# A change to a kernel

A Trainium2 kernel in raw Bass. Each change is traced through the code before it is run; then its result is given, and at the end why.

## The inputs

From the reference program:

~~~python
D_MODEL = 1024
BATCH = 1
SEQ = 2048
DEPTH = 1
DEC_BATCH = 8
DEC_SEQ = 8
PAST_LEN = 8192
PAGE_SIZE = 128
N_HEADS = 8
N_KV_HEADS = 2
HEAD_DIM = 64
GQA_GROUP = N_HEADS // N_KV_HEADS
N_IDX_HEADS = 8
D_IDX = 64
TOPK_MAX = 256
HGRN_HEADS = 4
HGRN_DK = 128
HGRN_DV = 128
HGRN_CHUNK = 64
NUM_BUCKETS = 32
MAX_EXACT = 16
MAX_DISTANCE = 128
ATTN_WIDTH = N_HEADS * HEAD_DIM
HGRN_WIDTH = HGRN_HEADS * HGRN_DV
MIX_WIDTH = ATTN_WIDTH + HGRN_WIDTH
D_FF = 4 * D_MODEL
QUERY_BLOCK = 128
EPS = 1e-6
kernel_name = "hymba_dsa_hgrn2_sandwich_step"
_drawn_inputs = setup_inputs
def setup_inputs(seed: int = 0) -> dict:
    key = jax.random.key(seed)
    ks = jax.random.split(key, 24)
    n_pages = PAST_LEN // PAGE_SIZE
    used = DEC_BATCH * n_pages
    n_phys = used + max(1, used // 4)
    proj = sum(_split_sizes())
    def nrm(k, shape, scale=1.0):
        return jax.random.normal(k, shape, dtype=jnp.float32) * scale
    def gain(k, shape):
        return 1.0 + nrm(k, shape, 0.02)
    page_table = jax.random.permutation(ks[0], n_phys)[:used].reshape(DEC_BATCH, n_pages).astype(jnp.int32)
    return {
        "x_prompt": nrm(ks[1], (BATCH, SEQ, D_MODEL)),
        "x_sample": nrm(ks[2], (DEC_BATCH, DEC_SEQ, D_MODEL)),
        "cache_k": nrm(ks[3], (DEPTH, n_phys, PAGE_SIZE, N_KV_HEADS, HEAD_DIM)),
        "cache_v": nrm(ks[4], (DEPTH, n_phys, PAGE_SIZE, N_KV_HEADS, HEAD_DIM)),
        "cache_idx_k": nrm(ks[5], (DEPTH, n_phys, PAGE_SIZE, D_IDX)),
        "state_hgrn": nrm(ks[6], (DEPTH, DEC_BATCH, HGRN_HEADS, HGRN_DK, HGRN_DV), 0.5),
        "page_table": page_table,
        "rel_bias": nrm(ks[7], (NUM_BUCKETS, N_HEADS), 0.5),
        "hgrn_lb_logits": nrm(ks[8], (DEPTH + 1, HGRN_HEADS * HGRN_DK)),
        "norm_pre_mix": gain(ks[9], (DEPTH, D_MODEL)),
        "norm_post_mix": gain(ks[10], (DEPTH, D_MODEL)),
        "norm_pre_mlp": gain(ks[11], (DEPTH, D_MODEL)),
        "norm_post_mlp": gain(ks[12], (DEPTH, D_MODEL)),
        "w_in": nrm(ks[13], (DEPTH, D_MODEL, proj), D_MODEL ** -0.5),
        "w_out": nrm(ks[14], (DEPTH, MIX_WIDTH, D_MODEL), MIX_WIDTH ** -0.5),
        "hgrn_out_norm": gain(ks[15], (DEPTH, HGRN_WIDTH)),
        "w_up": nrm(ks[16], (DEPTH, D_MODEL, D_FF), D_MODEL ** -0.5),
        "w_down": nrm(ks[17], (DEPTH, D_FF, D_MODEL), D_FF ** -0.5),
    }
def setup_inputs(seed=0):
    import zlib
    import numpy as np
    out = dict(_drawn_inputs(seed))
    spreads = {}
    factors = {'norm_post_mix': 10.737,
     'norm_pre_mlp': 37.81,
     'norm_post_mlp': 61.421,
     'hgrn_out_norm': 10.901,
     'rel_bias': 3.639,
     'cache_k': 3.232}
    for name, (base, spread) in spreads.items():
        noise = np.random.default_rng([zlib.crc32(name.encode()), seed]).standard_normal(out[name].shape)
        drawn = base * np.exp(spread * noise) if base else spread * noise
        out[name] = __import__('jax').numpy.asarray(drawn.astype(out[name].dtype))
    for name, factor in factors.items():
        out[name] = (out[name] * factor).astype(out[name].dtype)
    return out
~~~

## The kernel

This version passes the check below. Parts that the changes do not touch are left out, as marked.

~~~python
import math
from contextlib import ExitStack
import numpy as np
import concourse.bass as bass
from concourse import mybir
F32 = mybir.dt.float32
F32R = mybir.dt.float32r
BF16 = mybir.dt.bfloat16
I32 = mybir.dt.int32
ALU = mybir.AluOpType
ACT = mybir.ActivationFunctionType
AX = mybir.AxisListType
D = 1024
T = 2048
NS, TS = 8, 8
TA = T + NS * TS
P = 128
KD = D // P
HEADS, KVH, DH = 8, 2, 64
GROUP = HEADS // KVH
# ... lines 21 to 38 left out
class Chain:
    def __init__(self, eng, sem, base=0):
        self.eng, self.sem, self.base, self.n = eng, sem, base, 0
    def __call__(self, ins):
        self.n += 1
        ins.then_inc(self.sem, 1)
        self.eng.wait_ge(self.sem, self.base + self.n)
# ... lines 46 to 50 left out
    def sem(name):
        return nc.alloc_semaphore(name)
# ... lines 53 to 56 left out
def projections(nc, io, sc):
    RAW = 3
    CW = 2 * ST
    KV = 328
    SR = NS * TS
# ... lines 62 to 67 left out
    with ExitStack() as ctx:
        sb, ps, sem = memory(nc, ctx)
# ... lines 70 to 72 left out
        aT, aT_s = sb("hT", [P, 2, 2, KD, ST], F32R), sb("hT_sample", [P, 2, KD, SR], F32R)
# ... lines 74 to 96 left out
        w_in = [sem(f"a_w{b}") for b in range(RAW)]
# ... lines 98 to 116 left out
        loads, loaded = [0] * RAW, []
# ... lines 118 to 126 left out
        def wait_unit(eng, i, kind, n):
            if n < 3:
                eng.wait_ge(u_done, 3 * (NK * i + KINDS.index(kind)) + n + 1)
            else:
                eng.wait_ge(w_used, unit(i, kind, 3) + 1)
        def wait_sample(eng, kind):
            eng.wait_ge(s_done, KINDS.index(kind) + 1)
        def flat(a):
            return a.rearrange("p c t -> p (c t)")
        with nc.Block() as block:
            @block.sync
            def _(sp):
                cols = io["w_in"][0].rearrange("(k p) c -> p k c", p=P)
                def load(g):
                    b, kind, kk = g % RAW, KINDS[g % PER // 4], g % 4
                    own = slice(2 * kk, 2 * kk + 2)
                    if kind == "kv":
                        dst = raw[:, b, 0:2 * KV].rearrange("p (k c) -> p k c", k=2)
                        sp.dma_start(dst[:, :, 0:256], cols[:, own, C_K:C_K + 256]).then_inc(w_in[b], 16)
                        sp.dma_start(dst[:, :, 256:KV], cols[:, own, C_KI:C_KI + 72]).then_inc(w_in[b], 16)
# ... lines 147 to 152 left out
                    else:
                        c0 = {"rq": C_RQ, "rf": C_RF, "qi": C_QI, "ri": C_RI, "rg": C_RG}[kind]
                        sp.dma_start(raw[:, b, :].rearrange("p (k c) -> p k c", k=2), cols[:, own, c0:c0 + ST]).then_inc(w_in[b], 16)
# ... lines 156 to 162 left out
                def store(i, p):
                    tok = slice(i * ST, (i + 1) * ST)
                    def rows(t):
                        return slice(i * ST + t * P, i * ST + (t + 1) * P)
# ... lines 167 to 195 left out
                def store_sample(p):
                    own = slice(T, TA)
# ... lines 198 to 258 left out
            def _(act):
                act.preload_act_table_set("natural_log_exp_and_others")
                def hi(g):
                    if g < ALL:
                        act.wait_ge(w_in[g % RAW], loaded[g])
# ... lines 264 to 266 left out
                        act.activation(w2[:, g % 2, 0, 0:w], raw[:, g % RAW, 0:w], ACT.Copy).then_inc(hi_rdy, 1)
# ... lines 268 to 305 left out
                def sample(p):
                    def rows(kind, b, n):
                        wait_sample(act, kind)
                        if n >= 2:
                            act.wait_ge(sT_ps, n - 1)
                        act.activation(zrow[:, b, :], acc[0:SR, bank_s(kind), :], ACT.Copy).then_inc(zrow_rdy, 1)
# ... lines 312 to 387 left out
            def _(dve):
# ... lines 389 to 403 left out
                def rows(i):
                    dve.wait_ge(rs_done, 2 * i + 2)
                    newton(stat[:, 3, :], stat[:, 1, :], stat[:, 2, :])
                    for t in range(4):
                        dve.tensor_scalar(xt[:, t, :], xt[:, t, :], stat[:, 3, t:t + 1], None, ALU.mult).then_inc(h_rdy, 1)
# ... lines 409 to 555 left out
            def _(pe):
# ... lines 557 to 590 left out
                for i in range(NST):
                    h = aT[:, i % 2, :, :, :]
                    for p in range(PER):
# ... lines 594 to 598 left out
                        for n in range(4):
# ... lines 600 to 604 left out
                            for k2 in range(2):
                                k = 2 * kk + k2
                                first, last = k == 0, k == KD - 1
# ... lines 608 to 658 left out
def recurrence_prompt(nc, io, sc, gidx, gkv, ahead):
    NCH = T // P
    ORDER = [6, 5, 0, 1, 2, 3, 4]
    SLOTS = LEVELS - 1
    SUBS = 2 * (LEVELS - 1)
    with ExitStack() as ctx:
        sb, ps, sem = memory(nc, ctx)
# ... lines 666 to 679 left out
        S = sb("state", [P, RH, P])
# ... lines 681 to 696 left out
        x_zero, x_pages, x_base, x_idx, x_ld, x_rows = (sem("r_x_" + n) for n in ("zero", "pages", "base", "idx", "ld", "rows"))
# ... lines 698 to 717 left out
        with nc.Block() as block:
# ... lines 719 to 791 left out
            def _(act):
# ... lines 793 to 810 left out
                def body(g, j, par):
# ... lines 812 to 819 left out
                    H = P // 2
# ... lines 821 to 847 left out
            def _(dve):
# ... lines 849 to 851 left out
                pages, odd, base = (ahead[n] for n in ("pages", "odd_half", "base"))
                dve.wait_ge(x_pages, 32)
                dve.tensor_scalar(base[:, 0, :], pages[:, :], 16.0, odd[:, 0:1], ALU.mult, ALU.add).then_inc(x_base, 1)
                dve.tensor_scalar(base[:, 1, :], pages[:, :], 8.0, odd[:, 1:2], ALU.mult, ALU.add).then_inc(x_base, 1)
# ... lines 856 to 986 left out
NT = T // P
FIRST = TOPK // P
SEARCHED = list(range(FIRST, NT))
NSRCH = len(SEARCHED)
WIDTH = [(i + 1) * P for i in range(NT)]
# ... lines 992 to 1034 left out
def load_index_queries(eng, sc, qr, n, done):
    i, b = SEARCHED[n], n % 2
    for half in range(2):
        src = sc["qiT"][:, 64 * half:64 * half + 64, i * P:(i + 1) * P].rearrange("b p t -> p b t")
        for r in range(0, P, 64):
            eng.dma_start(qr[r:r + 64, b, half:IH:2, :], src).then_inc(done, 16)
def score_prompt_and_search_sample(nc, io, sc, score, score_s, keep, first):
    UNITS = [(i, c, w, h) for i in SEARCHED for c, w in ([(0, WIDTH[i])] if WIDTH[i] <= 2 * ST else [(0, 2 * ST), (2 * ST, WIDTH[i] - 2 * ST)])
# ... lines 1043 to 1045 left out
        sb, ps, sem = memory(nc, ctx)
# ... lines 1047 to 1197 left out
def mark_prompt_and_recur_sample(nc, io, sc, score, keep):
# ... lines 1199 to 1203 left out
    with ExitStack() as ctx:
        sb, ps, sem = memory(nc, ctx)
# ... lines 1206 to 1235 left out
        TILES = SEARCHED[1:] + SEARCHED[:1]
# ... lines 1237 to 1449 left out
FPAIRS = FF // P // 2
def attend_prompt(nc, io, sc):
    PAIRS = [(i, n) for i in range(NT) for n in range(KVH)]
    UNITS = [(i, GROUP * n + g) for i, n in PAIRS for g in range(GROUP)]
    with ExitStack() as ctx:
        sb, ps, sem = memory(nc, ctx)
# ... lines 1456 to 1513 left out
        with nc.Block() as block:
# ... lines 1515 to 1548 left out
            def _(pool):
# ... lines 1550 to 1560 left out
                def weight_sums(c):
# ... lines 1562 to 1564 left out
                    if c < FPAIRS:
                        t = t.rearrange("p (o b d) -> p o b d", o=2, b=2)
                        b11, b12, b21, b22 = (t[:, o, b, :] for o in range(2) for b in range(2))
                        t1, t2, t3, t4 = (out[:, s, :] for s in range(4))
                        pool.tensor_tensor(t1, b12, b11, ALU.subtract).then_inc(sums_rdy, 1)
                        pool.tensor_tensor(t3, b22, b12, ALU.subtract).then_inc(sums_rdy, 1)
# ... lines 1571 to 1580 left out
                    if c < FPAIRS:
                        pool.tensor_tensor(t2, b22, t1, ALU.subtract).then_inc(sums_rdy, 1)
                        pool.wait_ge(sums_rdy, 4 * c + 3)
                        pool.tensor_tensor(t4, t2, b21, ALU.subtract).then_inc(sums_rdy, 1)
# ... lines 1585 to 1743 left out
            def _(dve):
# ... lines 1745 to 1775 left out
                def invert(p):
                    i, n = PAIRS[p]
                    hs = slice(GROUP * n, GROUP * (n + 1))
                    dve.wait_ge(p_rdy, GROUP * (p + 1))
                    dve.reciprocal(rec[:, i % 2, hs], rs[:, i % 2, hs]).then_inc(rec_rdy, 1)
                def finish(p):
                    i, n = PAIRS[p]
                    hs = slice(GROUP * n, GROUP * (n + 1))
# ... lines 1784 to 1820 left out
def index_sample(nc, io, sc, score, gidx, first, ahead):
    NG, NB = 64, 3
    with ExitStack() as ctx:
        sb, ps, sem = memory(nc, ctx)
# ... lines 1825 to 1987 left out
def mark_sample(nc, io, score, bad, keep):
    NX, Y = NR // 2, 4
    NG = NX // Y
    with ExitStack() as ctx:
        sb, ps, sem = memory(nc, ctx)
# ... lines 1993 to 1995 left out
        before, own = sb("y_before", [P, NG, P]), sb("y_own", [P, 2, Y * P])
# ... lines 1997 to 2005 left out
        own_rdy, rank_mm, t_rdy, bad_rdy = (sem("y_" + n) for n in ("own", "rank", "t", "bad"))
# ... lines 2007 to 2084 left out
def attend_sample_and_search_prompt(nc, io, sc, bad, gkv, score, keep):
# ... lines 2086 to 2090 left out
    with ExitStack() as ctx:
        sb, ps, sem = memory(nc, ctx)
# ... lines 2093 to 2143 left out
        with nc.Block() as block:
# ... lines 2145 to 2169 left out
            def _(pool):
                ksrc = io["cache_k"][0].rearrange("a (c r) n d -> (a c) (r n d)", c=8)
                vsrc = io["cache_v"][0].rearrange("a (c r) n d -> (a c) (r n d)", c=8)
                def place(g):
                    return g // (2 * LASTP), g // 2 % LASTP, g % 2
# ... lines 2175 to 2294 left out
            def _(act):
# ... lines 2296 to 2311 left out
                def copy(e, rows=P, w=ST):
# ... lines 2313 to 2315 left out
                    act.activation(turned[0:rows, e % TB, 0:w], tz[0:rows, e % TB, 0:w], ACT.Copy).then_inc(t_rdy, 1)
# ... lines 2317 to 2341 left out
            def _(dve):
# ... lines 2343 to 2385 left out
                def sums(pair):
# ... lines 2387 to 2429 left out
SR = NS * TS
HALVES, QUADS = 2, KD // 2
ORDER_OF_PRODUCTS = ("P1", "P2", "P6", "P5", "P7", "P3", "P4")
NPROD = len(ORDER_OF_PRODUCTS)
P1, P2, P6, P5, P7, P3, P4 = range(NPROD)
# ... lines 2435 to 2446 left out
def output_and_mlp(nc, io, sc):
    TILES = NT + 1
    LOAD, STAGE = 3, 3
    SAMPLE = 0
    RAW, SLOTS, AHEAD, UP_BANKS = 12, NPROD, 5, 8
    UNITS = [(h, f) for h in range(HALVES) for f in range(FPAIRS)]
    NU = len(UNITS)
    PIECES = []
    for h, f in UNITS:
        for i in range(NPROD):
            if f == 0:
                PIECES += [("x", h, i, q) for q in range(QUADS)]
            PIECES.append(("w", h, i, f))
    READY_AT = [n + 1 for n, piece in enumerate(PIECES) if piece[0] == "w"]
    EVICTED = {P2: 1, P6: 2, P5: 5, P7: 4, P3: 6, P4: 7}
    C12 = NPROD
    ORDER = (P6, P7, P4, P1, P5, P2, P3)
    ROWS_OF, HALF_K = 8, FPAIRS // 2
    STEPS = [(i, kk, r) for i in ORDER for kk in range(2) for r in range(ROWS_OF)]
    PHASES = 2 * NPROD
    BANKS, A_RAW, A_PARTS, B_RAW, S_RAW, S_PARTS = 6, 3, 2, 4, 3, 2
# ... lines 2468 to 2473 left out
    with ExitStack() as ctx:
        _, _, sem = memory(nc, ctx)
        def shared(name, shape):
            with ExitStack() as place:
                return memory(nc, place)[0](name, shape)
        with ExitStack() as world:
# ... lines 2480 to 2483 left out
            mr = sb("mix_in", [P, LOAD, D])
            aT = sb("mix_T", [P, 2, 2, KD, P], F32R)
            wo = sb("w_out_parts", [P, KD, 2, D], F32R)
            zs, xn, gpm = sb("product_rows", [P, 2, D]), sb("x_in", [P, LOAD, D]), sb("gain_post_mix", [P, D])
            hr, hT = sb("normed_rows", [P, 2, D]), sb("normed_T", [P, 2, KD, ST])
            sums = sb("x_sums", [P, 2, 4, QUADS * P])
            junk = sb("squares_out", [P, D], BF16)
            gain, ident, st = sb("gain_pre_mlp", [P, KD]), sb("identO", [P, P]), sb("stats_out", [P, 4, 2 * TILES])
            acc, tm, th = ps("out_acc", [P, 2, 2, ST]), ps("mix_turned", [P, 2 * ST]), ps("rows_turned", [P, 2 * ST])
        with ExitStack() as world:
            sb, ps, _ = memory(nc, world)
            raw = sb("up_raw", [P, RAW, ST])
            wp = sb("w_up_parts", [P, SLOTS, 2, ST], F32R)
            s1, u2, u4, u3 = (sb(n, [P, ST]) for n in ("first_product", "sum_two", "sum_four", "sum_three"))
            X_first = sb("x_parts_first", [P, 4, 2, QUADS, ST], F32R)
            H_even = sb("hidden_even", [P, NPROD + 1, ST])
            X_fifth = sb("x_parts_fifth", [P, 1, 2, QUADS, ST], F32R)
            X_last = sb("x_parts_last", [P, 2, 2, QUADS, ST], F32R)
            H_odd = sb("hidden_odd", [P, NPROD + 1, ST])
            uacc = ps("up_acc", [P, UP_BANKS, ST])
        with ExitStack() as world:
            sb, ps, _ = memory(nc, world)
            C = sb("down_sums", [P, ROWS_OF, 4, ST])
            braw, araw = sb("down_raw", [P, B_RAW, ST]), sb("hidden_raw", [P, A_RAW, D])
            B0 = sb("w_down_parts_even", [P, HALF_K, 2, ST], F32R)
            ap = sb("hidden_parts", [P, A_PARTS, 2, D], F32R)
            gpl = shared("gain_post_mlp", [P, D])
            xs = sb("x_parts_s", [P, KD, 2, SR], F32R)
            x1 = shared("x1_rows", [P, 2, D])
            sraw, sp_ = sb("sample_raw", [P, S_RAW, ST]), sb("sample_w_parts", [P, S_PARTS, 2, ST], F32R)
            hs = sb("hidden_parts_s", [P, 2 * FPAIRS, 2, SR], F32R)
# ... lines 2515 to 2517 left out
            B1 = sb("w_down_parts_odd", [P, HALF_K, 2, ST], F32R)
# ... lines 2519 to 2523 left out
        wo_in, mix_in, x_in = ([sem(f"o_{n}{b}") for b in range(LOAD)] for n in ("wo", "mix", "x"))
        wo_hi, wo_lo = sem("o_wo_hi"), sem("o_wo_lo")
        mix_ps, mix_hi, mix_lo = sem("o_mix_ps"), sem("o_mix_hi"), sem("o_mix_lo")
# ... lines 2527 to 2533 stand in the diff
        s1_rdy, ev, urelu_rdy, hid_rdy, hsum_rdy = sem("u_s1"), sem("u_ev"), sem("u_relu"), sem("u_hid"), sem("u_sum")
        hs_out = [sem(f"u_out{b}") for b in range(2)]
        a_in, b_in = [sem(f"d_a{b}") for b in range(A_RAW)], [sem(f"d_b{b}") for b in range(B_RAW)]
# ... lines 2537 to 2543 left out
        s_down, z1_rdy, z_rows, folded, s_rows = (sem("d_s_" + n) for n in ("down", "z1", "z_rows", "folded", "rows"))
        d_sq, d_ms, d_rt, d_chain, d_scaled, y_rdy, y_out = (sem("d_" + n) for n in ("sq", "ms", "rt", "chain", "scaled", "y", "y_out"))
        flat = lambda a: a.rearrange("b s d -> (b s) d")
        def rows(n):
            return SR if n == SAMPLE else P
        def tokens(n):
            return slice(T, TA) if n == SAMPLE else slice((n - 1) * P, n * P)
        def place(n):
            t = n - 1
            return t // 8, t // 4 % 2, t % 4
        def summed(n):
            h, a, r = place(n)
            return 4 * h + (r + 1 if a else 0)
        def quads(a, odd):
            return a.rearrange("p (q o) t -> p q o t", o=2)[:, :, odd, :]
        def X(i):
            return X_first[:, i, :, :, :] if i < 4 else X_fifth[:, 0, :, :, :] if i == 4 else X_last[:, i - 5, :, :, :]
        def H(u):
            return H_odd if u % 2 else H_even
        def product(h, f, i):
            return (FPAIRS * h + f) * NPROD + i
        def up_bank(n):
            return uacc[:, (n + 2) % UP_BANKS, :]
        def wait_x_stored(eng, h):
            eng.wait_ge(plain_out[0], 16 * 2 * 4 * (h + 1))
# ... lines 2569 to 2574 stand in the diff
            return dacc[:, (s + 2) % BANKS, :]
        def sample_pieces(s):
            x, of = s - SAMPLE_FROM, SAMPLE_TO - SAMPLE_FROM
            return range(NPIECE * x // of, NPIECE * (x + 1) // of) if 0 <= x < of else range(0)
# ... lines 2579 to 2597 left out
        def tokens_of(row):
            if row == "sample":
                return slice(T, TA)
            r, second = row
            t = (8 * (r // 4) + 4 * second + r % 4) * P
            return slice(t, t + P)
# ... lines 2604 to 2608 left out
        LAST_UP = NPROD * NU - 1
        with nc.Block() as block:
            @block.sync
            def _(sp):
                by_pair = io["w_up"][0].rearrange("(q o p) (f b c) -> p o q f b c", p=P, o=2, b=2, c=P)
                down = io["w_down"][0].rearrange("(f o p) (c d) -> p o f c d", o=2, p=P, c=2)
                def load(n):
                    b, pt_ = n % LOAD, rows(n)
                    if n >= LOAD:
                        sp.wait_ge(mix_ps, n - LOAD + 1)
                        sp.wait_ge(x1_out[b], 16 * (n // LOAD))
                        sp.wait_ge(hr_rdy, n - LOAD + 1)
# ... lines 2621 to 2626 stand in the diff
                    sp.dma_start(wraw[:, k % STAGE, :], io["w_out"][0, k * P:(k + 1) * P, :]).then_inc(wo_in[k % STAGE], 16)
                def load_up(g):
                    if g >= RAW:
                        sp.wait_ge(lo_rdy, g - RAW + 1)
                    dst = raw[:, g % RAW, :]
                    kind, h, i, x = PIECES[g]
                    if kind == "x":
                        if i == 0 and x == 0:
                            wait_x_stored(sp, h)
                        sp.dma_start(dst, sc["xc"][h, i, :, x, :]).then_inc(raw_in[g % RAW], 16)
                    elif i in (P1, P2, P4):
                        o, b = {P1: (0, 0), P2: (1, 0), P4: (1, 1)}[i]
# ... lines 2639 to 2651 stand in the diff
                    if m >= B_RAW:
                        sp.wait_ge(b_lo, m - B_RAW + 1)
                    if i in DOWN_PLAIN:
                        o, c = DOWN_PLAIN[i]
                        src = down[:, o, kp, c, :]
                    else:
                        src = sc["wt"][DOWN_SUMS[i], kp, :, :]
                    sp.dma_start(braw[:, m % B_RAW, :], src).then_inc(b_in[m % B_RAW], 16)
# ... lines 2660 to 2669 left out
                sp.dma_start(gpm[:, :], io["norm_post_mix"].to_broadcast([P, D])).then_inc(gpm_in, 16)
                sp.dma_start(gain[:, :], io["norm_pre_mlp"].rearrange("o (k p) -> p (o k)", p=P),
                             allow_slow_non_contiguous=True).then_inc(gain_in, 16)
                for k in range(STAGE, KD):
# ... lines 2674 to 2706 stand in the diff
                    if HALF_K + s < HALF_K * PHASES:
                        load_b(HALF_K + s)
                    for y in sample_pieces(s):
                        if loaded_w < NPIECE:
                            load_w(loaded_w)
                            loaded_w += 1
                    if s == SAMPLE_TO:
                        sp.wait_ge(w_used, NPIECE)
# ... lines 2715 to 2723 stand in the diff
                    pool.wait_ge(hT_rdy, n + 1)
                    for i, (block_of, odd) in X_PLAIN.items():
                        if block_of == a:
                            pool.dma_start(sc["xc"][h, i, :, :, own], quads(hT[:, a, :, own], odd)).then_inc(plain_out[a], 16)
# ... lines 2728 to 2744 stand in the diff
                            .then_inc(xsum_out[m % 2], 16)
                def hidden_sums(u):
                    z = H(u)
                    a11, a12, a21, a22 = z[:, P1, :], z[:, P2, :], z[:, C12, :], z[:, P4, :]
                    pool.wait_ge(hid_rdy, 4 * u + 3)
                    if u >= 2:
                        pool.wait_ge(hs_out[u % 2], 16 * NPROD * (u // 2))
                    pool.tensor_tensor(z[:, P5, :], a21, a22, ALU.add).then_inc(hsum_rdy, 1)
                    pool.tensor_tensor(z[:, P7, :], a11, a21, ALU.subtract).then_inc(hsum_rdy, 1)
                    pool.wait_ge(hsum_rdy, 4 * u + 1)
                    pool.tensor_tensor(z[:, P6, :], z[:, P5, :], a11, ALU.subtract).then_inc(hsum_rdy, 1)
# ... lines 2756 to 2761 stand in the diff
                        pool.wait_ge(a_lo, s - A_RAW + 1)
                    if r % 4 == 0:
                        for b in range(2):
                            pool.wait_ge(hs_out[b], 16 * NPROD * (FPAIRS * (r // 4) + HALF_K * (kk + 1)) // 2)
                    pool.dma_start(araw[:, s % A_RAW, :], sc["hs"][i, r, :, HALF_K * kk:HALF_K * (kk + 1), :].rearrange("p k t -> p (k t)"))\
                        .then_inc(a_in[s % A_RAW], 16)
                def load_x1(k):
# ... lines 2769 to 2772 left out
                    pool.dma_start(x1[0:rows_of(NORMS[k])[0], k % 2, :], sc["x1"][tokens_of(NORMS[k]), :]).then_inc(x1_in[k % 2], 16)
                def store(k):
                    pool.wait_ge(y_rdy, k + 1)
                    dst = flat(io["y_sample"]) if NORMS[k] == "sample" else flat(io["y_prompt"])[tokens_of(NORMS[k]), :]
# ... lines 2777 to 2793 stand in the diff
                        load_a(s + A_RAW)
                    if s == step_no(P1, 1, 0):
                        load_x1(0)
# ... lines 2797 to 2806 left out
            def _(act):
                def mix_high(n):
# ... lines 2809 to 2811 left out
                    w = rows(n)
                    act.activation(aT[:, n % 2, 0, :, 0:w], tm[:, :].rearrange("p (k t) -> p k t", k=KD)[:, :, 0:w], ACT.Copy).then_inc(mix_hi, 1)
                def square(n, norm, src):
                    c, pt_ = 2 * n + norm, rows(n)
                    act.activation(junk[0:pt_, :], src, ACT.Square, accum_out=st[0:pt_, 0, c:c + 1]).then_inc(o_sq, 1)
                    act.wait_ge(o_sq, c + 1)
                def root(n, norm):
                    c, pt_ = 2 * n + norm, rows(n)
                    act.wait_ge(o_ms, c + 1)
                    act.activation(st[0:pt_, 2, c:c + 1], st[0:pt_, 1, c:c + 1], ACT.Sqrt).then_inc(o_rt, 1)
                def up_high(g):
                    kind, h, i, x = PIECES[g]
                    act.wait_ge(raw_in[g % RAW], 16 * (g // RAW + 1))
                    if kind == "x":
# ... lines 2826 to 2833 stand in the diff
                            act.wait_ge(plain_out[0], 16 * 2 * NT // 2)
                            act.wait_ge(plain_out[1], 16 * NT // 2)
                        act.activation(X(i)[:, 0, x, :], raw[:, g % RAW, :], ACT.Copy).then_inc(hi_rdy, 1)
                    else:
                        n = product(h, x, i)
                        if n >= SLOTS:
                            act.wait_ge(mm_done, n - SLOTS + 1)
                        act.activation(wp[:, n % SLOTS, 0, :], raw[:, g % RAW, :], ACT.Copy).then_inc(hi_rdy, 1)
                def first_out(u):
                    n = NPROD * u
                    act.wait_ge(mm_done, n + 1)
                    if u:
                        act.wait_ge(ev, NPROD * (u - 1) + 2)
                    act.activation(s1[:, :], up_bank(n), ACT.Copy).then_inc(s1_rdy, 1)
                def square_hidden(u, c):
                    x = H(u)[:, (P1, P4, C12, P2)[c], :]
                    act.wait_ge(ev, NPROD * u + (1, 5, 6, 7)[c])
                    act.activation(x, x, ACT.Relu).then_inc(urelu_rdy, 1)
                    act.wait_ge(urelu_rdy, 4 * u + c + 1)
                    act.activation(x, x, ACT.Square).then_inc(hid_rdy, 1)
                def a_high(s):
                    act.wait_ge(a_in[s % A_RAW], 16 * (s // A_RAW + 1))
                    if s >= A_PARTS:
                        act.wait_ge(done, s - A_PARTS + 1)
                    act.activation(ap[:, s % A_PARTS, 0, :], araw[:, s % A_RAW, :], ACT.Copy).then_inc(a_hi, 1)
                def b_high(m):
                    ph, j = divmod(m, HALF_K)
                    act.wait_ge(b_in[m % B_RAW], 16 * (m // B_RAW + 1))
                    if ph == 0:
                        act.wait_ge(mm_done, LAST_UP - (4 if j < 2 else 3 if j < 6 else 2))
                    elif ph == 1:
                        act.wait_ge(mm_done, LAST_UP + 1)
                        if j >= 4:
                            act.wait_ge(hs_out[1], 16 * NPROD * NU // 2)
                    else:
                        act.wait_ge(done, ROWS_OF * (ph - 1))
                        if ORDER[ph // 2 - 1] in SAMPLE_DOWN:
                            act.wait_ge(s_down, downs(ORDER[ph // 2 - 1], ph % 2))
                    act.activation(B(ph)[:, j, 0, :], braw[:, m % B_RAW, :], ACT.Copy).then_inc(b_hi, 1)
# ... lines 2873 to 2877 left out
                def out_of_bank(s):
# ... lines 2879 to 2882 left out
                    if s == 0:
                        act.wait_ge(ev, NPROD * NU)
# ... lines 2885 to 2890 left out
                def sample_hidden_high(c):
                    act.wait_ge(shid_rdy, c + 1)
                    act.activation(hs[:, 4 * c:4 * c + 4, 0, :], tmp[:, :, :], ACT.Copy).then_inc(hs_hi, 1)
# ... lines 2894 to 2911 left out
                split = 0
                for n in range(TILES):
                    pt_, last = rows(n), n == TILES - 1
                    if not last:
                        mix_high(n + 1)
                    act.wait_ge(z_done, n + 1)
                    if n >= 2:
                        act.wait_ge(x1_rdy, n - 1)
# ... lines 2920 to 2939 stand in the diff
                        split += 1
                    if n >= 0 and n % NPROD == P1:
                        first_out(n // NPROD)
                        if n:
                            square_hidden(n // NPROD - 1, 3)
                    if n >= 0 and n % NPROD in (P6, P3, P4):
                        square_hidden(n // NPROD, (P6, P3, P4).index(n % NPROD))
                    if n == LAST_UP - 3:
# ... lines 2948 to 2956 stand in the diff
                        act.wait_ge(hs_out[0], 16 * NPROD * NU // 2)
                        a_high(1)
                square_hidden(NU - 1, 3)
                k = 0
                for s, (i, kk, r) in enumerate(STEPS):
# ... lines 2962 to 2974 left out
                    if HALF_K + s < HALF_K * PHASES:
                        b_high(HALF_K + s)
# ... lines 2977 to 2987 left out
            def _(dve):
                o_link, d_link = Chain(dve, o_chain), Chain(dve, d_chain)
                def mix_low(n):
                    w = rows(n)
# ... lines 2992 to 2994 left out
                def mean_and_root(n, norm):
                    c, pt_ = 2 * n + norm, rows(n)
# ... lines 2997 to 3001 left out
                def turned_out(n):
                    w = rows(n)
                    dve.wait_ge(h_ps, n + 1)
                    if n == SAMPLE:
                        out = hT_s[:, :, :]
                    else:
                        h, a, r = place(n)
                        if h:
                            dve.wait_ge(xsum_rdy, 4 * (r + 1))
                            dve.wait_ge(plain_out[a], 16 * (2 - a) * 4)
# ... lines 3012 to 3017 stand in the diff
                    if kind == "x":
                        high, out = X(i)[:, 0, x, :], X(i)[:, 1, x, :]
                    else:
                        n = product(h, x, i)
                        high, out = wp[:, n % SLOTS, 0, :], wp[:, n % SLOTS, 1, :]
                    dve.tensor_tensor(out, raw[:, g % RAW, :], high.bitcast(F32), ALU.subtract).then_inc(lo_rdy, 1)
                def out_of_up_bank(n):
                    u, i = divmod(n, NPROD)
                    z, h = up_bank(n), H(u)
                    if i == P1:
                        return
                    dve.wait_ge(mm_done, n + 1)
                    if i == P2:
# ... lines 3031 to 3038 stand in the diff
                            dve.wait_ge(hs_out[u % 2], 16 * NPROD * (u // 2))
                            dve.wait_ge(hsum_rdy, 4 * (u - 1))
                        dve.tensor_tensor(h[:, P1, :], s1[:, :], z, ALU.add).then_inc(ev, 1)
                    elif i == P6:
                        dve.tensor_tensor(u2[:, :], s1[:, :], z, ALU.add).then_inc(ev, 1)
                    elif i == P5:
                        dve.wait_ge(ev, NPROD * u + 2)
                        dve.tensor_tensor(u4[:, :], u2[:, :], z, ALU.add).then_inc(ev, 1)
                    elif i == P7:
                        dve.wait_ge(ev, NPROD * u + 3)
                        dve.tensor_tensor(u3[:, :], u2[:, :], z, ALU.add).then_inc(ev, 1)
                        dve.wait_ge(ev, NPROD * u + 4)
# ... lines 3051 to 3059 left out
                def b_low(m):
                    ph, j = divmod(m, HALF_K)
                    dve.wait_ge(b_hi, m + 1)
                    dve.tensor_tensor(B(ph)[:, j, 1, :], braw[:, m % B_RAW, :], B(ph)[:, j, 0, :].bitcast(F32),
                                      ALU.subtract).then_inc(b_lo, 1)
# ... lines 3065 to 3097 left out
                def norm(k):
                    pt_, z = rows_of(NORMS[k])
                    c = slice(k, k + 1)
# ... lines 3101 to 3107 left out
                    dve.tensor_tensor(z, z, x1[0:pt_, k % 2, :], ALU.add).then_inc(y_rdy, 1)
# ... lines 3109 to 3123 left out
                def sample_hidden_low(c):
                    dve.wait_ge(hs_hi, c + 1)
                    dve.tensor_tensor(hs[:, 4 * c:4 * c + 4, 1, :], tmp[:, :, :], hs[:, 4 * c:4 * c + 4, 0, :].bitcast(F32),
# ... lines 3127 to 3132 left out
                dve.wait_ge(gain_in, 16)
                for n in range(TILES):
                    last = n == TILES - 1
                    if not last:
# ... lines 3137 to 3142 stand in the diff
                    dve.scalar_tensor_tensor(z, z, y, gpm[0:pt_, :], ALU.mult, ALU.mult).then_inc(o_scaled, 1)
# ... lines 3144 to 3161 stand in the diff
                        split += 1
                    if n >= 0:
                        out_of_up_bank(n)
                    if n == LAST_UP - 3:
# ... lines 3166 to 3174 stand in the diff
                        a_low(1)
                k = 0
                for s, (i, kk, r) in enumerate(STEPS):
                    if s == 1:
# ... lines 3179 to 3190 left out
                    if HALF_K + s < HALF_K * PHASES:
                        b_low(HALF_K + s)
# ... lines 3193 to 3211 left out
            def _(pe):
                def turn_mix(n):
                    pt_ = rows(n)
                    pe.wait_ge(mix_in[n % LOAD], 16 * (n // LOAD + 1))
                    if n:
                        pe.wait_ge(mix_lo, n)
                    for k in range(KD):
                        mm = pe.transpose(tm[:, k * P:k * P + pt_], mr[0:pt_, n % LOAD, k * P:(k + 1) * P], ident[0:pt_, 0:pt_])
                    mm.then_inc(mix_ps, 1)
                def turn_rows(n):
                    pt_ = rows(n)
                    pe.wait_ge(hr_rdy, n + 1)
                    if n:
                        pe.wait_ge(hT_rdy, n)
# ... lines 3226 to 3228 left out
                def up(n):
                    u, i = divmod(n, NPROD)
                    pe.wait_ge(lo_rdy, READY_AT[n])
                    if n < 2:
                        pe.wait_ge(z_rdy, TILES - 1)
                    elif n < 4:
                        pe.wait_ge(mix_lo, TILES)
                    elif n < 6:
                        pe.wait_ge(hT_rdy, TILES)
                    elif n < 8:
                        pe.wait_ge(z_rdy, TILES)
                    if n >= UP_BANKS:
                        v, j = divmod(n - UP_BANKS, NPROD)
                        if j == P1:
                            pe.wait_ge(s1_rdy, v + 1)
                        else:
                            pe.wait_ge(ev, NPROD * v + EVICTED[j])
                    for q in range(QUADS):
                        for b, a in PASSES:
                            mm = pe.matmul(up_bank(n), wp[:, n % SLOTS, b, q * P:(q + 1) * P], X(i)[:, a, q, :],
                                           start=(q == 0 and (a, b) == (0, 0)), stop=(q == QUADS - 1 and b == 1))
                    mm.then_inc(mm_done, 1)
                def fold_turn(c):
# ... lines 3252 to 3254 left out
                    else:
                        pe.wait_ge(const_in, 16)
                        pe.wait_ge(ev, NPROD * (NU - 1) + 4)
# ... lines 3258 to 3260 left out
                def sample_up(y):
                    pe.wait_ge(w_lo, y + 1)
                    c, k = divmod(y, 8)
                    if y == 0:
                        pe.wait_ge(xs_lo, 1)
                        pe.wait_ge(ev, NPROD * (NU - 1) + 5)
# ... lines 3267 to 3274 left out
                def sample_down(i, kk):
# ... lines 3276 to 3282 left out
                    for j in range(HALF_K):
# ... lines 3284 to 3316 left out
                for s, (i, kk, r) in enumerate(STEPS):
                    ph = s // ROWS_OF
                    if s < BANKS:
                        if s == 1:
                            pe.wait_ge(s1_rdy, NU)
                        else:
                            pe.wait_ge(ev, NPROD * (NU - 1) + (0, 0, 1, 2, 6, 7)[s])
# ... lines 3324 to 3328 left out
                    for j in range(HALF_K):
                        if r == 0:
                            pe.wait_ge(b_lo, HALF_K * ph + j + 1)
# ... lines 3332 to 3415 left out
    sc = {n: nc.dram_tensor("scratch_" + n, shape, F32).ap() for n, shape in _SCRATCH.items()}
# ... lines 3417 to 3420 left out
~~~

## The check

Each version is built for the chip and then run in the instruction-level simulator with its race detector on. The run must end, and the outputs must be finite and agree with the reference within bounds. A version can fail by a data race, a semaphore race, a deadlock, NaN or inf, wrong values, a read of memory that it has not written, or a refusal by the build. The simulator fills memory that was never written with NaN and refuses most reads of bytes that still belong to an earlier tile.

## Change 1, to the kernel above

~~~diff
--- before.py
+++ after.py
@@ -2527,7 +2527,7 @@
         z_done, z_rdy, o_sq, o_ms, o_rt, o_chain = (sem("o_" + n) for n in ("z", "zs", "sq", "ms", "rt", "chain"))
         o_scaled, x1_rdy, hr_rdy, h_ps, hT_rdy = (sem("o_" + n) for n in ("scaled", "x1_rows", "hr", "h_ps", "hT"))
         xsum_rdy = sem("o_sum")
-        x1_out = [sem(f"o_x1_out{b}") for b in range(LOAD)]
+        x1_out, last_x1_out = [sem(f"o_x1_out{b}") for b in range(LOAD)], sem("o_last_x1_out")
         plain_out, xsum_out, s_out = [sem(f"o_plain{a}") for a in range(2)], [sem(f"o_sums{b}") for b in range(2)], sem("o_s_out")
         raw_in = [sem(f"u_raw{b}") for b in range(RAW)]
         hi_rdy, lo_rdy, mm_done = sem("u_hi"), sem("u_lo"), sem("u_mm")
@@ -2569,6 +2569,10 @@
             eng.wait_ge(plain_out[1], 16 * 4 * (h + 1))
             for b in range(2):
                 eng.wait_ge(xsum_out[b], 16 * 4 * 2 * (h + 1))
+        def wait_x1_stored(eng):
+            for b in range(LOAD):
+                eng.wait_ge(x1_out[b], 16 * len(range(b, TILES - 1, LOAD)))
+            eng.wait_ge(last_x1_out, 16)
         def B(ph):
             return B1 if ph % 2 else B0
         def down_bank(s):
@@ -2621,6 +2625,9 @@
                     x = flat(io["x_sample"]) if n == SAMPLE else flat(io["x_prompt"])[tokens(n), :]
                     sp.dma_start(mr[0:pt_, b, :], sc["mix"][tokens(n), :]).then_inc(mix_in[b], 16)
                     sp.dma_start(xn[0:pt_, b, :], x).then_inc(x_in[b], 16)
+                def store_x1(n):
+                    sp.wait_ge(x1_rdy, n + 1)
+                    sp.dma_start(sc["x1"][tokens(n), :], xn[0:rows(n), n % LOAD, :]).then_inc(x1_out[n % LOAD], 16)
                 def load_wo(k):
                     if k >= STAGE:
                         sp.wait_ge(wo_lo, k - STAGE + 1)
@@ -2639,13 +2646,6 @@
                         sp.dma_start(dst.rearrange("p (q c) -> p q c", q=QUADS), by_pair[:, o, :, x, b, :]).then_inc(raw_in[g % RAW], 16)
                     else:
                         sp.dma_start(dst, sc["ws"][x, UP_SUMS[i], :, :]).then_inc(raw_in[g % RAW], 16)
-                def store_hidden(u):
-                    h, f = UNITS[u]
-                    sp.wait_ge(hid_rdy, 4 * u + 4)
-                    sp.wait_ge(hsum_rdy, 4 * u + 4)
-                    for i in range(NPROD):
-                        sp.dma_start(sc["hs"][i, 4 * h:4 * h + 4, :, f, :].rearrange("r p t -> p r t"),
-                                     H(u)[:, i, :].rearrange("p (r t) -> p r t", r=4)).then_inc(hs_out[u % 2], 16)
                 def load_b(m):
                     ph, j = divmod(m, HALF_K)
                     i, kp = ORDER[ph // 2], HALF_K * (ph % 2) + j
@@ -2674,33 +2674,32 @@
                     load_wo(k)
                 load(2)
                 for n in range(TILES - LOAD):
+                    store_x1(n)
                     load(n + LOAD)
                     if n == 4:
                         sp.wait_ge(hT_rdy, 1)
                         sp.dma_start(sc["hT_s"], hT_s[:, :, :].rearrange("p k t -> p (k t)")).then_inc(s_out, 16)
+                store_x1(TILES - LOAD)
                 sp.wait_ge(s_out, 16)
-                loaded = 0
+                for g in range(RAW):
+                    load_up(g)
+                store_x1(TILES - 2)
+                loaded = RAW
                 for u in range(NU):
                     for i in range(NPROD):
                         upto = READY_AT[min(NPROD * u + i, len(READY_AT) - 1)] + RAW
                         while loaded < min(upto, len(PIECES)):
                             load_up(loaded)
                             loaded += 1
-                        if u == NU - 1 and i == 1:
-                            sp.wait_ge(mm_done, LAST_UP - 5)
-                            for m in range(B_RAW):
-                                load_b(m)
-                        if u and i == 4:
-                            store_hidden(u - 1)
+                sp.wait_ge(mm_done, LAST_UP - 5)
+                for m in range(HALF_K):
+                    load_b(m)
                 sp.wait_ge(hs_out[0], 16 * NPROD * NU // 2)
-                for m in range(B_RAW, HALF_K):
-                    load_b(m)
                 sp.wait_ge(mm_done, LAST_UP - 1)
                 for y in range(S_RAW):
                     load_w(y)
                 sp.wait_ge(mm_done, LAST_UP)
                 sp.dma_start(xs_raw[:, :, :].rearrange("p k t -> p (k t)"), sc["hT_s"]).then_inc(xs_in, 16)
-                store_hidden(NU - 1)
                 sp.dma_start(fold[:, :], io["fold"][:, 0:SR]).then_inc(const_in, 16)
                 loaded_w = S_RAW
                 for s in range(len(STEPS)):
@@ -2715,9 +2714,10 @@
                         sp.dma_start(gpl[:, :], io["norm_post_mlp"].to_broadcast([P, D])).then_inc(gpl_in, 16)
             @block.gpsimd
             def _(pool):
-                def store_x1(n):
+                def store_last_x1():
+                    n = TILES - 1
                     pool.wait_ge(x1_rdy, n + 1)
-                    pool.dma_start(sc["x1"][tokens(n), :], xn[0:rows(n), n % LOAD, :]).then_inc(x1_out[n % LOAD], 16)
+                    pool.dma_start(sc["x1"][tokens(n), :], xn[:, n % LOAD, :]).then_inc(last_x1_out, 16)
                 def forms(n):
                     h, a, r = place(n)
                     own = slice(r * P, (r + 1) * P)
@@ -2728,17 +2728,6 @@
                     if not a:
                         return
                     m = summed(n) - 1
-                    t1, t3, t2, t4 = (sums[:, m % 2, s, :].rearrange("p (q t) -> p q t", q=QUADS) for s in range(4))
-                    b11, b21 = (quads(hT[:, 0, :, own], odd) for odd in range(2))
-                    b12, b22 = (quads(hT[:, 1, :, own], odd) for odd in range(2))
-                    if m >= 2:
-                        pool.wait_ge(xsum_out[m % 2], 64 * (m // 2))
-                    pool.tensor_tensor(t1, b12, b11, ALU.subtract).then_inc(xsum_rdy, 1)
-                    pool.tensor_tensor(t3, b22, b12, ALU.subtract).then_inc(xsum_rdy, 1)
-                    pool.wait_ge(xsum_rdy, 4 * m + 1)
-                    pool.tensor_tensor(t2, b22, t1, ALU.subtract).then_inc(xsum_rdy, 1)
-                    pool.wait_ge(xsum_rdy, 4 * m + 3)
-                    pool.tensor_tensor(t4, t2, b21, ALU.subtract).then_inc(xsum_rdy, 1)
                     pool.wait_ge(xsum_rdy, 4 * m + 4)
                     for i, s in X_SUMS.items():
                         pool.dma_start(sc["xc"][h, i, :, :, own], sums[:, m % 2, s, :].rearrange("p (q t) -> p q t", q=QUADS))\
@@ -2756,6 +2745,13 @@
                     pool.wait_ge(hid_rdy, 4 * u + 4)
                     pool.wait_ge(hsum_rdy, 4 * u + 3)
                     pool.tensor_tensor(z[:, P3, :], a12, z[:, P6, :], ALU.subtract).then_inc(hsum_rdy, 1)
+                def store_hidden(u):
+                    h, f = UNITS[u]
+                    pool.wait_ge(hid_rdy, 4 * u + 4)
+                    pool.wait_ge(hsum_rdy, 4 * u + 4)
+                    for i in range(NPROD):
+                        pool.dma_start(sc["hs"][i, 4 * h:4 * h + 4, :, f, :].rearrange("r p t -> p r t"),
+                                     H(u)[:, i, :].rearrange("p (r t) -> p r t", r=4)).then_inc(hs_out[u % 2], 16)
                 def load_a(s):
                     i, kk, r = STEPS[s]
                     if s >= A_RAW:
@@ -2777,17 +2773,17 @@
                     pool.dma_start(dst, rows_of(NORMS[k])[1]).then_inc(y_out, 16)
                     if k + 2 < len(NORMS):
                         load_x1(k + 2)
-                for n in range(TILES + 2):
-                    if n >= 3:
-                        forms(n - 2)
-                    if n < TILES:
-                        store_x1(n)
+                for n in range(1, TILES):
+                    if n == TILES - 2:
+                        store_last_x1()
+                    forms(n)
                 for u in range(NU):
                     if u == NU - 1:
                         pool.wait_ge(mm_done, LAST_UP - 4)
                         for s in range(A_RAW):
                             load_a(s)
                     hidden_sums(u)
+                    store_hidden(u)
                 k = 0
                 for s in range(len(STEPS)):
                     if s + A_RAW < len(STEPS):
@@ -2826,8 +2822,7 @@
                         if h:
                             act.wait_ge(mm_done, product(h - 1, FPAIRS - 1, i) + 1)
                         elif i == 4 and x == 0:
-                            for b in range(LOAD):
-                                act.wait_ge(x1_out[b], 16 * len(range(b, TILES, LOAD)))
+                            wait_x1_stored(act)
                             act.wait_ge(h_ps, TILES)
                         elif i == 5 and x == 0:
                             act.wait_ge(xsum_rdy, 4 * NT // 2)
@@ -2920,20 +2915,18 @@
                     z = zs[0:pt_, n % 2, :]
                     act.activation(z.rearrange("p (a d) -> p a d", a=2), acc[0:pt_, n % 2, :, :], ACT.Copy).then_inc(z_rdy, 1)
                     act.wait_ge(z_rdy, n + 1)
+                    if last:
+                        for g in range(READY_AT[0]):
+                            up_high(g)
                     square(n, 0, z)
-                    if last:
-                        up_high(0)
-                        up_high(1)
                     root(n, 0)
                     if last:
-                        for g in range(2, 5):
+                        for g in range(READY_AT[0], READY_AT[1]):
                             up_high(g)
                     act.wait_ge(x1_rdy, n + 1)
                     square(n, 1, xn[0:pt_, n % LOAD, :])
-                    if last:
-                        up_high(5)
                     root(n, 1)
-                split = 6
+                split = READY_AT[1]
                 for n in range(-AHEAD, len(READY_AT)):
                     while n + AHEAD < len(READY_AT) and split < READY_AT[n + AHEAD]:
                         up_high(split)
@@ -2948,9 +2941,11 @@
                         b_high(0)
                         b_high(1)
                     if n == LAST_UP - 2:
-                        for m in range(2, 6):
-                            b_high(m)
+                        b_high(2)
+                        b_high(3)
                         a_high(0)
+                        b_high(4)
+                        b_high(5)
                     if n == LAST_UP - 1:
                         b_high(6)
                         b_high(7)
@@ -3012,6 +3007,23 @@
                         out = hT[:, a, :, r * P:(r + 1) * P]
                     dve.tensor_tensor(out, th[:, :].rearrange("p (k t) -> p k t", k=KD)[:, :, 0:w],
                                       gain[:, :].rearrange("p (k o) -> p k o", o=1).to_broadcast([P, KD, w]), ALU.mult).then_inc(hT_rdy, 1)
+                def x_sums(n):
+                    h, a, r = place(n)
+                    if not a:
+                        return
+                    m, own = summed(n) - 1, slice(r * P, (r + 1) * P)
+                    t1, t3, t2, t4 = (sums[:, m % 2, s, :].rearrange("p (q t) -> p q t", q=QUADS) for s in range(4))
+                    b11, b21 = (quads(hT[:, 0, :, own], odd) for odd in range(2))
+                    b12, b22 = (quads(hT[:, 1, :, own], odd) for odd in range(2))
+                    dve.wait_ge(hT_rdy, n + 1)
+                    if m >= 2:
+                        dve.wait_ge(xsum_out[m % 2], 64 * (m // 2))
+                    dve.tensor_tensor(t1, b12, b11, ALU.subtract).then_inc(xsum_rdy, 1)
+                    dve.tensor_tensor(t3, b22, b12, ALU.subtract).then_inc(xsum_rdy, 1)
+                    dve.wait_ge(xsum_rdy, 4 * m + 1)
+                    dve.tensor_tensor(t2, b22, t1, ALU.subtract).then_inc(xsum_rdy, 1)
+                    dve.wait_ge(xsum_rdy, 4 * m + 3)
+                    dve.tensor_tensor(t4, t2, b21, ALU.subtract).then_inc(xsum_rdy, 1)
                 def up_low(g):
                     kind, h, i, x = PIECES[g]
                     dve.wait_ge(hi_rdy, g + 1)
@@ -3031,8 +3043,7 @@
                         dve.wait_ge(s1_rdy, u + 1)
                         if u == 0:
                             dve.wait_ge(o_sq, 2 * TILES)
-                            for b in range(LOAD):
-                                dve.wait_ge(x1_out[b], 16 * len(range(b, TILES, LOAD)))
+                            wait_x1_stored(dve)
                         elif u == 1:
                             wait_x_stored(dve, 1)
                         else:
@@ -3137,6 +3148,9 @@
                         mix_low(n + 1)
                     if n >= 2:
                         turned_out(n - 2)
+                    if last:
+                        for g in range(READY_AT[0]):
+                            up_low(g)
                     pt_, b = rows(n), n % LOAD
                     z, x = zs[0:pt_, n % 2, :], xn[0:pt_, b, :]
                     y = mean_and_root(n, 0)
@@ -3144,18 +3158,21 @@
                     dve.wait_ge(x_in[b], 16 * (n // LOAD + 1))
                     dve.wait_ge(o_scaled, n + 1)
                     dve.tensor_tensor(x, x, z, ALU.add).then_inc(x1_rdy, 1)
-                    if last:
-                        turned_out(n - 1)
-                        for g in range(READY_AT[0]):
-                            up_low(g)
                     y = mean_and_root(n, 1)
                     if n >= 2:
                         dve.wait_ge(h_ps, n - 1)
                     dve.tensor_scalar(hr[0:pt_, n % 2, :], x, y, None, ALU.mult).then_inc(hr_rdy, 1)
+                    if n >= 3:
+                        x_sums(n - 2)
+                turned_out(TILES - 2)
                 for g in range(READY_AT[0], READY_AT[1]):
                     up_low(g)
                 turned_out(TILES - 1)
-                split = READY_AT[1]
+                for g in range(READY_AT[1], READY_AT[3]):
+                    up_low(g)
+                x_sums(TILES - 2)
+                x_sums(TILES - 1)
+                split = READY_AT[3]
                 for n in range(-AHEAD, len(READY_AT)):
                     while n + AHEAD < len(READY_AT) and split < READY_AT[n + AHEAD]:
                         up_low(split)
@@ -3166,9 +3183,11 @@
                         b_low(0)
                         b_low(1)
                     if n == LAST_UP - 2:
-                        for m in range(2, 6):
-                            b_low(m)
+                        b_low(2)
+                        b_low(3)
                         a_low(0)
+                        b_low(4)
+                        b_low(5)
                     if n == LAST_UP - 1:
                         b_low(6)
                         b_low(7)
~~~

### Trace

1. Hunks in order.
 - Semaphores: adds `last_x1_out` and `wait_x1_stored` (`x1_out` at 16 × count of tiles 0..15, plus 16 on the new one).
 - Sync queue: gains `store_x1` for tiles 0..15, loses `store_hidden`, issues `load_up(0..11)` before `store_x1(15)`, and issues `load_b(0..7)` together ahead of the `hs_out[0]` wait.
 - Pool: keeps only the x1 store of tile 16, loses the four input sums (`sums`, `xsum_rdy`), gains `store_hidden` after each `hidden_sums`, and has a new tile order.
 - Act: uses `wait_x1_stored`; `up_high(0..4)` moves ahead of `square(16,0)` and 5..9 ahead of `x1_rdy`; `split = READY_AT[1]`; `a_high(0)` moves between `b_high(3)` and `b_high(4)`.
 - Vector: gains `x_sums`, moves `up_low` and `turned_out` around the last tile, sets `split = READY_AT[3]`, and moves `a_low(0)` as Act moved `a_high(0)`.

2. Constants: TILES = 17, NPROD = 7, FPAIRS = 16, NU = 32, LAST_UP = 223, RAW = 12, B_RAW = 4, A_RAW = 3, HALF_K = 8. `READY_AT` starts 5, 10, 15, 20, 25.

3. Do the x1 counts agree? `range(b, 16, 3)` gives 6, 5, 5 for b = 0, 1, 2. Sync stores 0..13 in the loop, then 14, then 15, which gives those numbers. Tile 16 increments only `last_x1_out`, to 16. `load(3)` waits `x1_out[0] >= 16`, issued just before by `store_x1(0)`; `load(16)` waits `x1_out[1] >= 80`, from tiles 1, 4, 7, 10, 13, the last of which is issued just before it. The counts close.

4. Can sync stick at `load_up(0)` before `store_x1(15)`? `wait_x_stored(sp, 0)` needs the forms of tiles 1..8. Those need `x_sums(8)`, issued on Vector at trip 10, and neither needs the store of tile 15. Pieces 0..11 need no `lo_rdy`. `store_x1(15)` then needs `x1_rdy >= 16`, from Vector trip 15, before any `up_low`. No cycle.

5. Are the moved sums ordered? At trip n, `turned_out(n-2)` precedes `x_sums(n-2)`, which waits `hT_rdy >= n-1`. Trip 7 handles tile 5, m = 0: `xsum_rdy` 1 and 2 come from t1 and t3; t2 waits for 1; t4 waits for 4m+3 = 3. Tile 13 has m = 4 and waits `xsum_out[0] >= 128`, from m = 0 and 2. Tile 16 has m = 7 and waits `xsum_out[1] >= 192`, which includes m = 5, from forms(14). Pool issues forms(14) before `store_last_x1` and needs only `x_sums(14)`, issued at trip 16. `turned_out(9)` at trip 11 waits `xsum_rdy >= 4`, from trip 7. This closes on both buffer reuse and progress.

6. Does the tail of Act and Vector deadlock? Vector performs lows 0..19 before `x_sums(15)` and `x_sums(16)`. Act performs highs 0..9 in the last tile trip and 10..19 at n = -3 and -2, and none of them waits for `xsum_rdy`. Piece 20 (i == 4) waits `wait_x1_stored`, fed by pool at tile 15's turn once `x1_rdy` is 17. Piece 25 (i == 5) waits `xsum_rdy >= 32`, and by then Vector has had every high it needs. No cycle.

7. Is the early `up_high(0)` safe against `wo` readers? Act has already waited `z_done >= 17`, after the last output product. The lows follow `hi_rdy`. The first-world prefix is left out, so exact overlaps there cannot be formed.

8. Does `store_hidden` on pool lose a wait? It keeps `hid_rdy >= 4u+4` and `hsum_rdy >= 4u+4`, and the 4u+4 increment is pool's own P3 subtraction, so the store waits for its completion. For u = 30 the store precedes `load_a(0)`, so `hs_out[0]` reaches 16·7·16 = 1792 without the last unit. Closed.

9. Does `load_b(4..7)` ahead of `hs_out[0]` stall? `load_b(4)` waits `b_lo >= 1`, from `b_low(0)` at Vector's n = 220, which needs `b_high(0)` at Act's n = 220 and `load_b(0)`. All are available. No stall.

10. What memory does `a_high(0)` write? In KiB per partition, the second world is `raw` 0–24, `wp` 24–52, four sums 52–60, `X_first` 60–124, `H_even` 124–140. Each X(i) takes 16, so X(3) is 108–124 with its low half at 116–124. The third world is `C` 0–64, `braw` 64–72, `araw` 72–84, `B0` 84–116, `ap` 116–132. Do the code's waits support this placement? In `b_high`, j < 2 waits LAST_UP-4 (84–92, X(1)), j < 6 waits LAST_UP-3 (92–108, X(2)), and the rest LAST_UP-2 (108–116, X(3)). The match is exact. So `ap[:, 0, 0, :]` is 116–120, low parts of X(3), which product n = 220 (31·7+3, P5) reads through `X(i)[:, a, q, :]` with a = 1. That read is finished only at `mm_done >= 221`.

11. What ordered that write before the change? `a_high` waits only for `a_in`. Pool's load behind it waits `mm_done >= 219` and `hs_out >= 448`, neither of which reaches 221. The cover was indirect: `b_high(4)` waits `b_in[0] >= 32`; `load_b(4)` waits `b_lo >= 1`; `b_low(0)` follows `out_of_up_bank(220)` on Vector, which waits `mm_done >= 221`. `a_high(0)` stood after `b_high(4)` and inherited it.

12. Does anything replace it after the change? The new order on Act is `b_high(2)`, `b_high(3)`, `a_high(0)`, `b_high(4)`. The first two use `b_in[2]` and `b_in[3]` at 16, from loads with m < B_RAW and no `b_lo` wait, and then `mm_done >= LAST_UP - 3` = 220. That value is raised by the last matmul of product 219. At n = 220 and 221 Act has no `square_hidden` (i = 3 and 4). Its earlier work is `square_hidden(31, 0)` on `ev >= 218` and `b_high(0)`, `b_high(1)` on `mm_done >= 219`. The last weight high waits only `mm_done >= 217`. Nothing reaches 221.

13. Is the overlap live? Product 220 starts on TensorE right behind 219 and reads all four q of the low half. Act may start writing 116–120 as soon as 219 is done, its two B copies are made and `araw` slot 0 has landed. The Trainium skill's overview says engines run in parallel and synchronise only through semaphores, so no engine order helps. `a_low(0)`, by contrast, follows `out_of_up_bank(221)` on Vector, which waits 222, so that write is covered.

14. Weighing: the store moves, the input sums and the progress of the tail all close. The write by `a_high(0)` against product 220's read of X(3) is left with no ordering path, and the moved call took the only one away. If the copy landed first, the values would also be wrong, but the unordered access comes before that. The expected result is a data race report in SBUF between Act and TensorE near the end of the up projection.

Verdict before the run: it fails with a data race (chance of passing: 10 in 100).

### Result

The version failed with a data race.

~~~text
RaceCondition: Single-core race (core 0)
WRITE(hidden_parts) without proper synchronization with prior op READ(x_parts_first) which is PE instruction #13292, but this WRITE is only synchronized with PE instructions through #13290.
Prior Instruction I-37987 :  PE Matmult out=[dt.float32@up_acc_set+3072:[[4096, 128], [1, 512]]] in=[dt.float32r@x_parts_first_set+14336:[[16384, 128], [1, 512]], dt.float32r@w_up_parts_set+3072:[[7168, 128], [1, 128]]] start_tensor_calc=False stop_tensor_calc=False tile_size=(128, 128) tile_position=(0, 0) 
Current Instruction I-29470 : ACT Activation wait:S[d_a0]>=16 out=[dt.float32r@hidden_parts_set:[[4096, 128], [1, 1024]]] in=[dt.float32@hidden_raw_set:[[3072, 128], [1, 1024]], 0, 1, 0] func=ActivationFunctionType.Copy  update:S[d_a_hi]++1
~~~

## Trying a fix

Steps 10 to 13 found this fault: `hidden_parts` is `ap`, and offset 14336 of `x_parts_first` is X(3)'s low half, read by product 220. `a_high(0)` carries only `d_a0` >= 16. A repair must supply `mm_done` >= 221 before it; a wait keeps the new call order.

~~~diff
--- before.py
+++ after.py
@@ -2944,4 +2944,5 @@
                         b_high(2)
                         b_high(3)
+                        act.wait_ge(mm_done, LAST_UP - 2)
                         a_high(0)
                         b_high(4)
~~~

`LAST_UP - 2` is 221, raised by product 220's last matmul, so every read of X(3) precedes the copy. Product 220 needs only splits and bank evictions that precede this wait, so no cycle forms. The remaining risk is a fault hidden behind this one: the sync queue lost its `hid_rdy` and `hsum_rdy` waits with `store_hidden`, and the placement of `fold` is not printed. A pass is the more probable outcome. Chance of passing: 83 in 100.

The patched version passed the check.

The run confirms that 221 before `a_high(0)` closes the race, in the simulator and not on a chip. The patch cures the fault and keeps the new call order. `b_high(4)` and `b_high(5)` behind it waited for product 220 already, through `b_in`, `load_b(4)` and `load_b(5)`, and the `b_low` calls that follow `out_of_up_bank(220)`, so the new wait adds no product to what they wait for. The doubt about `fold` rested on left-out lines, and the check found no fault there. No other printed place needs mending.

## Why change 1 failed

The deciding rule, that a write must be synchronised with an earlier read of the same bytes by another engine, is in the message. Before the change the order of calls gave that path by way of `b_high(4)`, `load_b(4)` and `b_low(0)`, without any wait of `a_high` itself. The Trainium skill's architecture page likewise calls unsynchronised concurrent access a real hazard, so a chip could compute a wrong product. Whether its timing would hit is not run.

The trace in hindsight. The forecast was right. Steps 10 to 12 decide it, and they hold: the 116–120 KiB overlay, the lost path through `b_high(4)`, and the 220 that remains where 221 is needed. Step 7 left the first-world overlaps open because their prefix is left out; the patched version, which keeps those moves, settles that for the simulator, and bears out what steps 3 to 6, 8 and 9 found on order, progress and counts. Step 13's remark that `a_low(0)` is covered also stands.

To carry over. When a copy into overlaid memory moves ahead of a neighbour on the same engine, list the waits that the neighbour supplied, including those reached through a DMA's semaphore, and check that the remaining ones still cover the last reads and writes of those bytes by other engines and DMAs.
